# A change to a kernel

A Trainium2 kernel in Tile for eight cores. Each change is traced through the code before it is run; then its result is given, and at the end why.

## The inputs

From the reference program:

~~~python
D_MODEL = 2048
BATCH = 1
SEQ = 512
DEPTH = 1
CHUNK = 64
D_RNN = D_MODEL
LRU_HEADS = 8
LRU_BLOCK = D_RNN // LRU_HEADS
LRU_C = 8.0
CONV_W = 4
D_POOL = D_MODEL // 2
POOL_WINDOWS = (2, 4, 8, 16)
POOL_GROUPS = len(POOL_WINDOWS)
POOL_GW = D_POOL // POOL_GROUPS
N_BRANCH = 2
D_IN = 2 * D_RNN + D_POOL + N_BRANCH * D_MODEL
D_FF = 5632
FFN_CONV_W = 3
N_ADA = 6
EPS = 1e-6
kernel_name = "hybrid_rglru_pool_streaming_trunk"
_drawn_inputs = setup_float32
def setup_float32(seed: int = 0) -> dict:
    key = jax.random.key(0)
    ks = jax.random.split(key, 32)
    L, D = DEPTH, D_MODEL
    f32 = jnp.float32
    def nrm(k, shape, fan_in, mult=1.0):
        return jax.random.normal(k, shape, f32) * (mult * fan_in ** -0.5)
    def small(k, shape, s=0.02):
        return jax.random.normal(k, shape, f32) * s
    u = jax.random.uniform(ks[10], (L, D_RNN), f32, 0.9, 0.999)
    sig = u ** (1.0 / LRU_C)
    lam = jnp.log(sig) - jnp.log1p(-sig)
    return {
        "x": jax.random.normal(ks[0], (BATCH, SEQ, D), f32),
        "c": jax.random.normal(ks[1], (BATCH, D), f32),
        "ada_w": nrm(ks[2], (L, D, N_ADA * D), D, 0.5),
        "ada_b": small(ks[3], (L, N_ADA * D)),
        "norm_mix_g": 1.0 + small(ks[4], (L, D)),
        "w_in": nrm(ks[5], (L, D, D_IN), D),
        "b_in": small(ks[6], (L, D_IN)),
        "conv_w": nrm(ks[7], (L, CONV_W, D_RNN), CONV_W),
        "conv_b": small(ks[8], (L, D_RNN)),
        "lru_wa": nrm(ks[9], (L, LRU_HEADS, LRU_BLOCK, LRU_BLOCK), LRU_BLOCK),
        "lru_ba": small(ks[11], (L, D_RNN)),
        "lru_wx": nrm(ks[12], (L, LRU_HEADS, LRU_BLOCK, LRU_BLOCK), LRU_BLOCK),
        "lru_bx": small(ks[13], (L, D_RNN)),
        "lru_lambda": lam,
        "pool_w": nrm(ks[14], (L, POOL_GROUPS, POOL_GW, POOL_GW), POOL_GW),
        "pool_b": small(ks[15], (L, D_POOL)),
        "pool_scale": 1.0 + small(ks[16], (L, D_POOL), 0.1),
        "proj_a": nrm(ks[17], (L, D_RNN, D), D_RNN),
        "proj_b": nrm(ks[18], (L, D_POOL, D), D_POOL),
        "w_out": nrm(ks[19], (L, D, D), D),
        "norm_ffn_g": 1.0 + small(ks[20], (L, D)),
        "w_up": nrm(ks[21], (L, D, 2 * D_FF), D),
        "ffn_conv_w": nrm(ks[22], (L, FFN_CONV_W, 2 * D_FF), FFN_CONV_W),
        "ffn_conv_b": small(ks[23], (L, 2 * D_FF)),
        "w_down": nrm(ks[24], (L, D_FF, D), D_FF),
        "final_g": 1.0 + small(ks[25], (D,)),
    }
def setup_float32(seed=0):
    import zlib
    import numpy as np
    out = dict(_drawn_inputs(seed))
    spreads = {}
    factors = {'norm_mix_g': 8.0,
     'b_in': 4.934,
     'conv_b': 4.944,
     'lru_wa': 2.674,
     'lru_ba': 45.294,
     'lru_bx': 21.689,
     'pool_b': 22.136,
     'pool_scale': 3.803,
     'norm_ffn_g': 8.0,
     'ffn_conv_b': 8.0,
     'final_g': 2.718}
    for name, (base, spread) in spreads.items():
        noise = np.random.default_rng([zlib.crc32(name.encode()), seed]).standard_normal(out[name].shape)
        drawn = base * np.exp(spread * noise) if base else spread * noise
        out[name] = jnp.asarray(drawn.astype(out[name].dtype))
    for name, factor in factors.items():
        out[name] = (out[name] * factor).astype(out[name].dtype)
    return out
def setup_inputs():
    return {k: jnp.asarray(v).astype(jnp.bfloat16) for k, v in setup_float32(0).items()}
~~~

## The kernel

This version passes the check below.

~~~python
import numpy as np
import ml_dtypes
import concourse.bass as bass
import concourse.tile as tile
from concourse import mybir
AX = ("core_a", "core_b", "hbm")
ACT = mybir.ActivationFunctionType
ALU = mybir.AluOpType
BF = mybir.dt.bfloat16
F32 = mybir.dt.float32
GROUPS = [list(range(8))]
EPS = 1e-6
PE_ = mybir.EngineType.PE
POOL_ = mybir.EngineType.Pool
SP_ = mybir.EngineType.SP
ACT_ = mybir.EngineType.Activation
def input_shard_spec():
    return {
        "conv_w": (None, None, AX),
        "conv_b": (None, AX),
        "lru_wa": (None, AX, None, None),
        "lru_wx": (None, AX, None, None),
        "lru_ba": (None, AX),
        "lru_bx": (None, AX),
        "lru_lambda": (None, AX),
        "proj_a": (None, None, AX),
        "proj_b": (None, None, AX),
        "w_out": (None, None, AX),
        "norm_ffn_g": (None, AX),
        "pool_w": (None, ("core_a", "core_b"), None, "hbm"),
        "pool_b": (None, AX),
        "pool_scale": (None, AX),
        "w_down": (None, AX, None),
    }
def _tables():
    wins = [2, 4, 8, 16]
    pt = np.zeros((8, 128, 24), np.float32)
    for r in range(8):
        w = wins[r // 2]
        for l, lv in enumerate((1, 2, 4, 8)):
            pt[r, :, l] = 1.0 if w > lv else 0.0
        pt[r, :, 4] = 1.0 / w
        for t in range(16):
            pt[r, :, 8 + t] = w / min(t + 1, w)
    sel = np.zeros((128, 8, 128), np.float32)
    for R in range(8):
        for a in range(16):
            for cb in range(8):
                sel[R * 16 + a, cb, a * 8 + cb] = 1.0
    bo = np.zeros((128, 128), np.float32)
    for q in range(128):
        for s in range(128):
            bo[q, s] = 1.0 / 2048 if q // 8 == s // 8 else 0.0
    sel8 = np.zeros((8, 128), np.float32)
    for q in range(128):
        sel8[q % 8, q] = 1.0
    return pt, sel.reshape(128, 1024), bo, sel8
def kernel(tc, ins, outs):
    nc = tc.nc
    out = outs[0]
    pid = nc.partition_id()
    pt_np, sel_np, bo_np, sel8_np = _tables()
    bf = ml_dtypes.bfloat16
    d_pt = nc.inline_tensor(pt_np, name="pooltab")
    d_sel = nc.inline_tensor(sel_np.astype(bf), name="selbig")
    d_bo = nc.inline_tensor(bo_np, name="blockones")
    d_sel8 = nc.inline_tensor(sel8_np, name="sel8")
    d_id = nc.inline_tensor(np.eye(128, dtype=np.float32).astype(bf), name="ident")
    import contextlib
    es = contextlib.ExitStack()
    with es:
        cp = es.enter_context(tc.tile_pool(name="const", bufs=1))
        wp = es.enter_context(tc.tile_pool(name="wts", bufs=1))
        ap_ = es.enter_context(tc.tile_pool(name="acts", bufs=1))
        tp = es.enter_context(tc.tile_pool(name="tmp", bufs=2))
        wq = es.enter_context(tc.tile_pool(name="wq", bufs=9))
        pp = es.enter_context(tc.tile_pool(name="psum", bufs=8, space=bass.MemoryType.PSUM))
        def ps(dt=F32, w=512):
            return pp.tile([128, w], dt, tag="ps", name="ps")
        es.enter_context(tc.manual_schedule(engines={PE_, POOL_, SP_, ACT_}))
        xall = ap_.tile([128, 4, 2048], BF, name="xall", tag="R1")
        xn = [xall[:, t, :] for t in range(4)]
        c16 = cp.tile([16, 128], BF, name="c16")
        nc.sync.dma_start(out=c16[:], in_=ins["c"][0].rearrange("(r p) -> r p", p=128))
        nc.scalar.dma_start(out=xn[0], in_=ins["x"][0, 0:128, :])
        ident = cp.tile([128, 128], BF, name="ident")
        nc.sync.dma_start(out=ident[:], in_=d_id[:, :])
        nc.scalar.dma_start(out=xn[1], in_=ins["x"][0, 128:256, :])
        for t in (2, 3):
            nc.sync.dma_start(out=xn[t], in_=ins["x"][0, t * 128 : (t + 1) * 128, :])
        vg28 = cp.tile([28, 128], BF, name="vg28")
        nc.scalar.dma_start(out=vg28[0:16, :], in_=ins["norm_mix_g"][0].rearrange("(r p) -> r p", p=128))
        nc.scalar.dma_start(
            out=vg28[16:28, :],
            in_=ins["ada_b"][0].rearrange("(s c) -> s c", s=6)[:, bass.ds(pid * 256, 256)].rearrange("s (r p) -> s r p", p=128),
        )
        adav = ins["ada_w"][0].rearrange("(j p) (s c) -> p j s c", p=128, s=6)
        ada = {}
        def hold(dst, src):
            nc.vector.tensor_copy(dst, src)
        def ada_load(sg, split=1, gate=None, pool=None):
            t = (pool or wq).tile([128, 16, 256], BF, name=f"ada{sg}", tag="w8" if pool is None else "R0")
            q = 16 // split
            if gate is not None:
                hold(t[0:1, 0, 0:1], gate)
            for i in range(split):
                nc.sync.dma_start(
                    out=t[:, i * q : (i + 1) * q, :], in_=adav[:, i * q : (i + 1) * q, sg, bass.ds(pid * 256, 256)]
                )
            ada[sg] = t
        ada_load(1, 2)
        ada_load(0, 2)
        v2a = cp.tile([21, 128], BF, name="v2a")
        v2b = cp.tile([8, 128], BF, name="v2b")
        v3 = cp.tile([64, 128], BF, name="v3")
        nc.vector.memset(v3[:], 0.0)
        def rows(v2, eng, r0, n, src):
            eng.dma_start(out=v2[r0 : r0 + n, :], in_=src.rearrange("(r p) -> r p", p=128))
        b_in = ins["b_in"][0]
        nc.gpsimd.dma_start(out=v2a[0:8, :], in_=ins["conv_w"][0].rearrange("k (r p) -> (k r) p", p=128))
        rows(v2a, nc.gpsimd, 8, 2, ins["conv_b"][0])
        nc.gpsimd.dma_start(
            out=v2a[16:20, :],
            in_=b_in[0:4096].rearrange("(s c) -> s c", s=2)[:, bass.ds(pid * 256, 256)].rearrange("s (r p) -> s r p", p=128),
        )
        rows(v2a, nc.gpsimd, 20, 1, b_in[bass.ds(pid * 128 + 4096, 128)])
        rows(v2a, nc.gpsimd, 10, 2, ins["lru_ba"][0])
        rows(v2a, nc.gpsimd, 12, 2, ins["lru_bx"][0])
        rows(v2a, nc.gpsimd, 14, 2, ins["lru_lambda"][0])
        w_in = ins["w_in"][0].rearrange("(j p) c -> p j c", p=128)
        def wload(name, src, ncol, split=1, gate=None):
            t = wq.tile([128, 16, ncol], BF, name=name, tag="w8") if ncol == 256 else ap_.tile([128, 16, ncol], BF, name=name, tag="X")
            q = 16 // split
            for i in range(split):
                if gate is not None and i == split - 1:
                    hold(t[0:1, i * q, 0:1], gate)
                nc.sync.dma_start(out=t[:, i * q : (i + 1) * q, :], in_=src[:, i * q : (i + 1) * q, :])
            return t
        ones8 = cp.tile([8, 128], F32, name="ones8")
        nc.vector.memset(ones8[:], 1.0 / 2048)
        epst = cp.tile([128, 1], F32, name="epst")
        nc.vector.memset(epst[:], EPS)
        onesb = cp.tile([128, 1], BF, name="onesb")
        nc.vector.memset(onesb[:], 1.0)
        cact = cp.tile([16, 128], BF, name="cact")
        nc.scalar.activation(cact[:], c16[:], ACT.Silu)
        identf = cp.tile([128, 128], F32, name="identf")
        nc.vector.tensor_copy(identf[:], ident[:])
        pst = ps(BF)
        nc.tensor.transpose(pst[:, 0:16], cact[:], ident[0:16, 0:16])
        cT = cp.tile([128, 16], BF, name="cT")
        nc.vector.tensor_copy(cT[:], pst[:, 0:16])
        vg = cp.tile([128, 28], F32, name="vg")
        nc.tensor.transpose(pst[:, 16:44], vg28[:], ident[0:28, 0:28])
        nc.vector.tensor_copy(vg[:], pst[:, 16:44])
        hT = ap_.tile([128, 16, 512], BF, name="hT", tag="H")
        sst_ = []
        jnk = ap_.tile([128, 2, 2048], BF, name="jnk", tag="PT")
        def xnorm(t):
            junk = jnk[:, t % 2, :]
            ss = tp.tile([128, 1], F32, name="ssx", bufs=4)
            if t < 2:
                nc.vector.tensor_tensor_reduce(
                    out=junk, in0=xn[t], in1=xn[t], scale=1.0 / 2048, scalar=0.0, op0=ALU.mult, op1=ALU.add, accum_out=ss[:]
                )
            else:
                nc.scalar.activation(junk, xn[t], ACT.Square, scale=float(2048 ** -0.5), accum_out=ss[:])
            sst_.append(ss)
        def xnorm2(t):
            ss = sst_[t]
            rr = tp.tile([128, 1], F32, name="rrx")
            nc.scalar.activation(rr[:], ss[:], ACT.Sqrt, bias=epst[:])
            nc.vector.reciprocal(rr[:], rr[:])
            nc.vector.tensor_scalar(out=xn[t], in0=xn[t], scalar1=rr[:], scalar2=None, op0=ALU.mult)
        def xtrans(t):
            for q in range(4):
                p = ps(BF)
                for i in range(4):
                    j = q * 4 + i
                    nc.tensor.transpose(p[:, i * 128 : (i + 1) * 128], xn[t][:, j * 128 : (j + 1) * 128], ident[:])
                dst = hT[:, q * 4 : q * 4 + 4, t * 128 : (t + 1) * 128]
                src = p[:].rearrange("p (i f) -> p i f", i=4)
                if t >= 2 and q % 2:
                    nc.scalar.copy(dst, src)
                else:
                    nc.vector.tensor_copy(dst, src)
        xnorm(0)
        xnorm2(0)
        xnorm(1)
        xnorm2(1)
        xnorm(2)
        xnorm2(2)
        xnorm(3)
        xnorm2(3)
        xtrans(0)
        xtrans(1)
        def matvec(sg, dst):
            wt = ada[sg]
            p = [ps(), ps()]
            for j in range(16):
                for m in range(2):
                    nc.tensor.matmul(
                        p[m][:, 0:1], lhsT=wt[:, j, m * 128 : (m + 1) * 128], rhs=cT[:, j : j + 1],
                        start=(j == 0), stop=(j == 15),
                    )
            for m in range(2):
                nc.vector.tensor_add(dst[:, m : m + 1], p[m][:, 0:1], vg[:, 16 + 2 * sg + m : 17 + 2 * sg + m])
        modo = cp.tile([128, 6, 2], F32, name="modo")
        matvec(1, modo[:, 0, :])
        xtrans(2)
        matvec(0, modo[:, 1, :])
        xtrans(3)
        modall = ap_.tile([128, 8, 2, 2], F32, name="modall")
        with tc.collective(replica_groups=GROUPS, shared_outs=[modall[:]], sems=1) as cc:
            sm = cc.sems
            inc = cc.remote_dma_broadcast_einops(modall[:], modo[:, 0:2, :], remote_sem=sm[0], repeat="R p s m -> S p R s m")
            cc.wait_inc(sm[0], inc, acquire=[modall[:]])
        nc.gpsimd.dma_start(
            out=v2b[0:4, :],
            in_=b_in[5120:9216].rearrange("(s c) -> s c", s=2)[:, bass.ds(pid * 256, 256)].rearrange("s (r p) -> s r p", p=128),
        )
        rows(v2b, nc.gpsimd, 4, 2, ins["norm_ffn_g"][0])
        rows(v2b, nc.gpsimd, 6, 1, ins["pool_b"][0])
        rows(v2b, nc.gpsimd, 7, 1, ins["pool_scale"][0])
        pwo = wp.tile([128, 2, 128], BF, name="pwo")
        nc.gpsimd.dma_start(out=pwo[:], in_=ins["pool_w"][0, 0].rearrange("(j p) c -> p j c", p=128))
        xo = ap_.tile([128, 4, 256], BF, name="xo", tag="S0")
        nc.gpsimd.dma_start(
            out=xo[:], in_=ins["x"][0].rearrange("(t p) c -> p t c", p=128)[:, :, bass.ds(pid * 256, 256)]
        )
        fcw, fcb = ins["ffn_conv_w"][0], ins["ffn_conv_b"][0].rearrange("(k c) -> k c", k=1)
        for k0, src in ((0, fcw), (3, fcb)):
            nk = src.shape[0]
            for base, off in ((0, 0), (20, 5632)):
                nc.gpsimd.dma_start(
                    out=v3[base + k0 * 5 : base + (k0 + nk) * 5, :],
                    in_=src[:, bass.ds(pid * 704 + off, 640)].rearrange("k (r p) -> k r p", p=128),
                )
            nc.gpsimd.dma_start(
                out=v3[40 + k0 : 40 + k0 + nk, :].rearrange("k (h c) -> k h c", h=2),
                in_=src.rearrange("k (h c) -> k h c", h=2)[:, :, bass.ds(pid * 704 + 640, 64)],
            )
        selbig = cp.tile([128, 8, 128], BF, name="selbig")
        nc.gpsimd.dma_start(out=selbig[:], in_=d_sel[:, :].rearrange("p (c q) -> p c q", c=8))
        bo = cp.tile([128, 128], F32, name="bo")
        nc.gpsimd.dma_start(out=bo[:], in_=d_bo[:, :])
        sel8 = cp.tile([8, 128], F32, name="sel8")
        nc.gpsimd.dma_start(out=sel8[:], in_=d_sel8[:, :])
        fg8 = cp.tile([8, 256], BF, name="fg8")
        nc.gpsimd.dma_start(out=fg8[:], in_=ins["final_g"].rearrange("(r p) -> r p", p=256))
        w_xr = wload("w_xr", w_in[:, :, bass.ds(pid * 256, 256)], 256, split=2, gate=modo[0:1, 1, 0:1])
        wa = wp.tile([128, 2, 256], BF, name="wa")
        nc.sync.dma_start(out=wa[:], in_=ins["lru_wa"][0, 0].rearrange("(j p) c -> p j c", p=128))
        wx = wp.tile([128, 2, 256], BF, name="wx")
        nc.sync.dma_start(out=wx[:], in_=ins["lru_wx"][0, 0].rearrange("(j p) c -> p j c", p=128))
        pooltab = cp.tile([128, 24], F32, name="pooltab")
        nc.sync.dma_start(out=pooltab[:], in_=d_pt[bass.ds(pid, 1), :, :].rearrange("o p f -> (o p) f"))
        w_pl = wload("w_pl", w_in[:, :, bass.ds(pid * 128 + 4096, 128)], 128)
        w_g = wload("w_g", w_in[:, :, bass.ds(pid * 256 + 2048, 256)], 256)
        gs1 = cp.tile([128, 8, 2], F32, name="gs1")
        nc.vector.scalar_tensor_tensor(
            out=gs1[:], in0=modall[:, :, 0, :], scalar=1.0, in1=vg[:, 0:16].rearrange("p (r m) -> p r m", m=2),
            op0=ALU.add, op1=ALU.mult,
        )
        sh1 = modall[:, :, 1, :]
        for j in range(16):
            g1, b1 = gs1[:, j // 2, j % 2 : j % 2 + 1], sh1[:, j // 2, j % 2 : j % 2 + 1]
            if j in (9, 12, 15):
                nc.scalar.activation(hT[:, j, :], hT[:, j, :], ACT.Identity, bias=b1, scale=g1)
            else:
                nc.vector.tensor_scalar(out=hT[:, j, :], in0=hT[:, j, :], scalar1=g1, scalar2=b1, op0=ALU.mult, op1=ALU.add)
        def zt(wt, m):
            p = ps()
            for j in range(16):
                nc.tensor.matmul(
                    p[:], lhsT=wt[:, j, m * 128 : (m + 1) * 128], rhs=hT[:, j, :], start=(j == 0), stop=(j == 15)
                )
            return p
        pv = ps(BF)
        nc.tensor.transpose(pv[:, 0:21], v2a[:], ident[0:21, 0:21])
        va = cp.tile([128, 21], F32, name="va")
        nc.vector.tensor_copy(va[:], pv[:, 0:21])
        vb = cp.tile([128, 8], F32, name="vb")
        wuv = ins["w_up"][0].rearrange("(j p) c -> p j c", p=128)
        w_up = []
        def wup_load(i, gate=None):
            nj = 3 if i < 5 else 1
            t = wq.tile([128, 3, 1408], BF, name=f"w_up{i}", tag="w8")
            if gate is not None:
                hold(t[0:1, 0, 0:1], gate)
            for d0, s0, n in ((0, 0, 704), (768, 5632, 640), (704, 5632 + 640, 64)):
                nc.sync.dma_start(
                    out=t[:, 0:nj, d0 : d0 + n],
                    in_=wuv[:, i * 3 : i * 3 + nj, bass.ds(pid * 704 + s0, n)],
                )
            w_up.append(t)
        xrb = ap_.tile([128, 2, 512], BF, name="xrb", tag="S1")
        def xconv(m):
            p = zt(w_xr, m)
            xs = tp.tile([128, 515], F32, name="xs", tag="g2", bufs=10)
            nc.vector.memset(xs[:, 0:3], 0.0)
            nc.scalar.activation(xs[:, 3:515], p[:], ACT.Identity, bias=va[:, 16 + m : 17 + m])
            xr = tp.tile([128, 512], F32, name="xr", tag="g2", bufs=10)
            nc.vector.tensor_scalar(
                out=xr[:], in0=xs[:, 3:515], scalar1=va[:, 6 + m : 7 + m], scalar2=va[:, 8 + m : 9 + m],
                op0=ALU.mult, op1=ALU.add,
            )
            for k in (2, 1, 0):
                dst = xrb[:, m, :] if k == 0 else xr[:]
                nc.vector.scalar_tensor_tensor(
                    out=dst, in0=xs[:, k : k + 512], scalar=va[:, 2 * k + m : 1 + 2 * k + m], in1=xr[:],
                    op0=ALU.mult, op1=ALU.add,
                )
            return xs
        xs = xconv(0)
        w_ga = wload("w_ga", w_in[:, :, bass.ds(pid * 256 + 5120, 256)], 256, gate=xs[0:1, 3:4])
        xs = xconv(1)
        w_gb = wload("w_gb", w_in[:, :, bass.ds(pid * 256 + 7168, 256)], 256, gate=xs[0:1, 3:4])
        lam = va[:, 14:16]
        nl = cp.tile([128, 2], F32, name="nl")
        nl_a = cp.tile([128, 2], F32, name="nl_a")
        nc.scalar.activation(nl_a[:], lam, ACT.Abs)
        nc.scalar.activation(nl_a[:], nl_a[:], ACT.Exp, scale=-1.0)
        nc.vector.tensor_scalar_add(nl_a[:], nl_a[:], 1.0)
        nc.scalar.activation(nl_a[:], nl_a[:], ACT.Ln)
        nc.vector.tensor_scalar_min(nl[:], lam, 0.0)
        nc.vector.tensor_sub(nl[:], nl[:], nl_a[:])
        nl4 = cp.tile([128, 2], F32, name="nl4")
        nl8 = cp.tile([128, 2], F32, name="nl8")
        nln4 = cp.tile([128, 2], F32, name="nln4")
        nc.vector.tensor_scalar_mul(nl4[:], nl[:], 4.0)
        nc.vector.tensor_scalar_mul(nl8[:], nl[:], 8.0)
        nc.vector.tensor_scalar_mul(nln4[:], nl[:], -4.0)
        hb = cp.tile([128, 4], F32, name="hb")
        nc.vector.tensor_scalar_mul(hb[:], va[:, 10:14], 0.5)
        p = zt(w_pl, 0)
        xp = tp.tile([128, 528], F32, name="xp", tag="g2", bufs=10)
        xq = tp.tile([128, 528], F32, name="xq", tag="g2", bufs=10)
        x0 = tp.tile([128, 512], F32, name="x0", tag="g2", bufs=10)
        nc.vector.memset(xp[:, 0:16], 0.0)
        nc.vector.memset(xq[:, 0:16], 0.0)
        nc.scalar.activation(xp[:, 16:528], p[:], ACT.Identity, bias=va[:, 20:21])
        nc.scalar.activation(x0[:], p[:], ACT.Identity, bias=va[:, 20:21])
        ada_load(2, gate=x0[0:1, 0:1])
        a, b = xp, xq
        for l, lv in enumerate((1, 2, 4, 8)):
            nc.vector.scalar_tensor_tensor(
                out=b[:, 16:528], in0=a[:, 16 - lv : 528 - lv], scalar=pooltab[:, l : l + 1], in1=a[:, 16:528],
                op0=ALU.mult, op1=ALU.add,
            )
            a, b = b, a
        nc.vector.tensor_mul(a[:, 16:32], a[:, 16:32], pooltab[:, 8:24])
        pm = tp.tile([128, 512], BF, name="pm", tag="g2", bufs=10)
        nc.vector.scalar_tensor_tensor(
            out=pm[:], in0=a[:, 16:528], scalar=pooltab[:, 4:5], in1=x0[:], op0=ALU.mult, op1=ALU.subtract
        )
        ya_all = ap_.tile([128, 8, 2, 512], BF, name="ya_all", tag="R0")
        p_all = ap_.tile([128, 8, 512], BF, name="p_all", tag="PA")
        yb = ap_.tile([128, 8, 512], BF, name="yb", tag="X")
        with tc.collective(replica_groups=GROUPS, shared_outs=[ya_all[:], p_all[:], yb[:]], sems=3) as cc:
            sm = cc.sems
            inc = cc.remote_dma_broadcast_einops(p_all[:], pm[:], remote_sem=sm[1], repeat="R p t -> S p R t")
            cc.wait_inc(sm[1], inc, acquire=[p_all[:]])
            p2 = ap_.tile([128, 2, 512], BF, name="p2")
            lg = []
            for m in range(2):
                pr = ps()
                for k in range(2):
                    nc.tensor.matmul(pr[:], lhsT=wa[:, k, m * 128 : (m + 1) * 128], rhs=xrb[:, k, :], start=(k == 0), stop=(k == 1))
                pi = ps()
                for k in range(2):
                    nc.tensor.matmul(pi[:], lhsT=wx[:, k, m * 128 : (m + 1) * 128], rhs=xrb[:, k, :], start=(k == 0), stop=(k == 1))
                lg.append((pr, pi))
            hts = []
            lt = []
            for m in range(2):
                pr, pi = lg[m]
                rt = tp.tile([128, 512], F32, name="rt", tag="g2", bufs=10)
                it = tp.tile([128, 512], F32, name="it", tag="g2", bufs=10)
                nc.scalar.activation(rt[:], pr[:], ACT.Tanh, bias=hb[:, m : m + 1], scale=0.5)
                nc.scalar.activation(it[:], pi[:], ACT.Tanh, bias=hb[:, 2 + m : 3 + m], scale=0.5)
                if m == 0:
                    ada_load(4, gate=it[0:1, 0:1])
                    nc.sync.dma_start(out=p2[:], in_=p_all[:, bass.ds((pid // 2) * 2, 2), :])
                else:
                    w_pbt = wq.tile([128, 8, 256], BF, name="w_pb", tag="w8")
                    w_pb = w_pbt[:]
                    hold(w_pb[0:1, 0, 0:1], it[0:1, 0:1])
                    nc.sync.dma_start(out=w_pb, in_=ins["proj_b"][0].rearrange("(j p) c -> p j c", p=128))
                    w_pa = wload("w_pa", ins["proj_a"][0].rearrange("(j p) c -> p j c", p=128), 256)
                at = tp.tile([128, 512], F32, name="at", tag="g2", bufs=10)
                e2 = tp.tile([128, 512], F32, name="e2", tag="g2", bufs=10)
                nc.scalar.activation(at[:], rt[:], ACT.Exp, scale=nl4[:, m : m + 1], bias=nl4[:, m : m + 1])
                nc.scalar.activation(e2[:], rt[:], ACT.Exp, scale=nl8[:, m : m + 1], bias=nl8[:, m : m + 1])
                nc.scalar.activation(rt[:], rt[:], ACT.Tanh, scale=nln4[:, m : m + 1], bias=nln4[:, m : m + 1])
                nc.vector.scalar_tensor_tensor(out=e2[:], in0=e2[:], scalar=1.0, in1=rt[:], op0=ALU.add, op1=ALU.mult)
                nc.vector.scalar_tensor_tensor(out=it[:], in0=it[:], scalar=1.0, in1=xrb[:, m, :], op0=ALU.add, op1=ALU.mult)
                lt.append((at, e2, it))
            for at, e2, it in lt:
                nc.scalar.activation(e2[:], e2[:], ACT.Sqrt, scale=0.25)
                nc.vector.tensor_mul(it[:], it[:], e2[:])
                ht = tp.tile([128, 512], F32, name="ht", tag="g2", bufs=10)
                nc.vector.tensor_tensor_scan(out=ht[:], data0=at[:], data1=it[:], initial=0.0, op0=ALU.mult, op1=ALU.add)
                hts.append(ht)
            gl = ap_.tile([128, 2, 512], BF, name="gl", tag="S2")
            ya = ap_.tile([128, 2, 512], BF, name="ya", tag="S3")
            for m in range(2):
                p = zt(w_g, m)
                nc.scalar.activation(gl[:, m, :], p[:], ACT.Gelu_apprx_tanh, bias=va[:, 18 + m : 19 + m])
            for m in range(2):
                nc.vector.tensor_mul(ya[:, m, :], hts[m][:], gl[:, m, :])
            inc = cc.remote_dma_broadcast_einops(ya_all[:], ya[:], remote_sem=sm[0], repeat="R p m t -> S p R m t")
            cc.wait_inc(sm[0], inc, acquire=[ya_all[:]])
            pv = ps(BF)
            nc.tensor.transpose(pv[:, 0:8], v2b[:], ident[0:8, 0:8])
            nc.vector.tensor_copy(vb[:], pv[:, 0:8])
            hg = cp.tile([128, 4], F32, name="hg")
            nc.vector.tensor_scalar_mul(hg[:], vb[:, 0:4], 0.5)
            ga = ap_.tile([128, 2, 512], BF, name="ga")
            gb = ap_.tile([128, 2, 512], BF, name="gb")
            def gate(i, wt, gt):
                for m in range(2):
                    p = zt(wt, m)
                    nc.scalar.activation(gt[:, m, :], p[:], ACT.Tanh, bias=hg[:, 2 * i + m : 2 * i + m + 1], scale=0.5)
            xoT = ap_.tile([128, 2, 512], BF, name="xoT")
            for m in range(2):
                p = ps(BF)
                for t in range(4):
                    nc.tensor.transpose(p[:, t * 128 : (t + 1) * 128], xo[:, t, m * 128 : (m + 1) * 128], ident[:])
                nc.vector.tensor_copy(xoT[:, m, :], p[:])
            gate(0, w_ga, ga)
            w_o = wload("w_o", ins["w_out"][0].rearrange("(j p) c -> p j c", p=128), 256, gate=ga[0:1, 1, 0:1])
            ada_load(3)
            pbs = cp.tile([128, 1], F32, name="pbs")
            nc.vector.tensor_mul(pbs[:], vb[:, 6:7], vb[:, 7:8])
            p = ps()
            for k in range(2):
                nc.tensor.matmul(p[:], lhsT=pwo[:, k, :], rhs=p2[:, k, :], start=(k == 0), stop=(k == 1))
            ybo = tp.tile([128, 512], BF, name="ybo", tag="g2", bufs=10)
            nc.vector.tensor_scalar(out=ybo[:], in0=p[:], scalar1=vb[:, 7:8], scalar2=pbs[:], op0=ALU.mult, op1=ALU.add)
            inc = cc.remote_dma_broadcast_einops(yb[:], ybo[:], remote_sem=sm[2], repeat="R p t -> S p R t")
            cc.wait_inc(sm[2], inc, acquire=[yb[:]])
        mgA = ap_.tile([128, 2, 8, 2, 256], BF, name="mgA", tag="R1")
        mgh = [mgA[:, 0], mgA[:, 1]]
        x2A = ap_.tile([128, 8, 2, 288], BF, name="x2A", tag="PT")
        x2B = ap_.tile([128, 8, 2, 256], BF, name="x2B", tag="PA")
        x2h = [x2A[:, :, :, 0:256], x2B[:]]
        sst = ap_.tile([8, 2, 256], F32, name="sst", tag="S0")
        ssh = [sst[:, h, :] for h in range(2)]
        m_sh2 = ap_.tile([128, 8, 2], F32, name="m_sh2")
        m_gt2 = ap_.tile([128, 8, 2], F32, name="m_gt2")
        col3 = tc.collective(
            replica_groups=GROUPS,
            shared_outs=[mgA[:], x2h[0], x2B[:], ssh[0], ssh[1], m_sh2[:], m_gt2[:]],
            sems=8,
        )
        cc = col3.__enter__()
        sm = cc.sems
        gate(1, w_gb, gb)
        wup_load(0)
        matvec(2, modo[:, 2, :])
        matvec(4, modo[:, 3, :])
        mc = cp.tile([128, 2], F32, name="mc")
        nc.vector.tensor_scalar_mul(mc[:], modo[:, 2, :], 0.5)
        gs2 = cp.tile([128, 2], F32, name="gs2")
        nc.vector.scalar_tensor_tensor(
            out=gs2[:], in0=modo[:, 3, :], scalar=1.0, in1=vb[:, 4:6], op0=ALU.add, op1=ALU.mult
        )
        x2b = ap_.tile([128, 2, 512], BF, name="x2b", tag="S3")
        rbt = ap_.tile([128, 2, 256], F32, name="rbt", tag="S1")
        rbs = [rbt[:, h, :] for h in range(2)]
        def wd_load(i):
            t = wq.tile([128, 2, 2048], BF, name=f"w_d{i}", tag="w8")
            nc.sync.dma_start(
                out=t[:, 0, :] if i == 2 else t[:],
                in_=ins["w_down"][0, 512:640, :] if i == 2
                else ins["w_down"][0, i * 256 : (i + 1) * 256, :].rearrange("(j p) c -> p j c", p=128),
            )
            if i == 2:
                nc.sync.dma_start(out=t[0:64, 1, :], in_=ins["w_down"][0, 640:704, :])
            return t
        for h in range(2):
            mg = tp.tile([128, 2, 256], BF, name="mg", tag="g2", bufs=10)
            hs = slice(h * 256, (h + 1) * 256)
            for m in range(2):
                pb = ps()
                for j in range(8):
                    nc.tensor.matmul(pb[:, 0:256], lhsT=w_pb[:, j, m * 128 : (m + 1) * 128], rhs=yb[:, j, hs], start=(j == 0), stop=(j == 7))
                tb = tp.tile([128, 256], F32, name="tb", tag="g2", bufs=10)
                nc.vector.scalar_tensor_tensor(out=tb[:], in0=gb[:, m, hs], scalar=1.0, in1=pb[:, 0:256], op0=ALU.add, op1=ALU.mult)
                if m == 0 and h == 1:
                    wup_load(1, tb[0:1, 0:1])
                pa = ps()
                for j in range(16):
                    nc.tensor.matmul(
                        pa[:, 0:256], lhsT=w_pa[:, j, m * 128 : (m + 1) * 128], rhs=ya_all[:, j // 2, j % 2, hs],
                        start=(j == 0), stop=(j == 15),
                    )
                ta = tp.tile([128, 256], F32, name="ta", tag="g2", bufs=10)
                nc.vector.scalar_tensor_tensor(out=ta[:], in0=ga[:, m, hs], scalar=1.0, in1=pa[:, 0:256], op0=ALU.add, op1=ALU.mult)
                nc.vector.tensor_add(mg[:, m, :], ta[:], tb[:])
            inc = cc.remote_dma_broadcast_einops(mgh[h], mg[:], remote_sem=sm[h], repeat="R p m t -> S p R m t")
            cc.wait_inc(sm[h], inc, acquire=[mgh[h]])
            if h == 0:
                matvec(3, modo[:, 4, :])
                inc = cc.remote_dma_broadcast_einops(m_sh2[:], modo[:, 4, :], remote_sem=sm[6], repeat="R p f -> S p R f")
                cc.wait_inc(sm[6], inc, acquire=[m_sh2[:]])
                for c in range(2):
                    nc.vector.tensor_copy(x2A[:, :, :, 256 + c], m_sh2[:])
        def wout(h, mid=None):
            hs = slice(h * 256, (h + 1) * 256)
            x2g = tp.tile([128, 2, 256], BF, name="x2g", tag="g2", bufs=10)
            x2s = tp.tile([128, 2, 256], BF, name="x2s", tag="g2", bufs=10)
            for m in range(2):
                p = ps()
                for j in range(16):
                    nc.tensor.matmul(
                        p[:, 0:256], lhsT=w_o[:, j, m * 128 : (m + 1) * 128], rhs=mgh[h][:, j // 2, j % 2, :],
                        start=(j == 0), stop=(j == 15),
                    )
                nc.vector.scalar_tensor_tensor(
                    out=x2b[:, m, hs], in0=p[:, 0:256], scalar=mc[:, m : m + 1], in1=xoT[:, m, hs], op0=ALU.mult, op1=ALU.add
                )
                nc.vector.tensor_scalar(
                    out=x2g[:, m, :], in0=x2b[:, m, hs], scalar1=gs2[:, m : m + 1], scalar2=None, op0=ALU.mult
                )
                nc.scalar.activation(x2s[:, m, :], x2b[:, m, hs], ACT.Square)
                if m == 0 and mid is not None:
                    mid()
            inc = cc.remote_dma_broadcast_einops(x2h[h], x2g[:], remote_sem=sm[2 + h], repeat="R p m t -> S p R m t")
            cc.wait_inc(sm[2 + h], inc, acquire=[x2h[h]])
            return x2s
        def sumsq(h, x2s):
            p = ps()
            for m in range(2):
                nc.tensor.matmul(p[0:1, 0:256], lhsT=onesb[:], rhs=x2s[:, m, :], start=(m == 0), stop=(m == 1))
            ssr = tp.tile([1, 256], F32, name="ssr", tag="g2", bufs=10)
            nc.vector.tensor_copy(ssr[:], p[0:1, 0:256])
            if h == 0:
                wup_load(2, ssr[0:1, 0:1])
            else:
                wup_load(3, ssr[0:1, 0:1])
                wup_load(4)
                wup_load(5)
            inc2 = cc.remote_dma_broadcast_einops(ssh[h], ssr[:], remote_sem=sm[4 + h], repeat="R p f -> S (R p) f")
            cc.wait_inc(sm[4 + h], inc2, acquire=[ssh[h]])
        def rstd(h):
            p = ps()
            nc.tensor.matmul(p[:, 0:256], lhsT=ones8[:], rhs=ssh[h], start=True, stop=True)
            nc.scalar.activation(rbs[h], p[:, 0:256], ACT.Sqrt, bias=epst[:])
            nc.vector.reciprocal(rbs[h], rbs[h])
        xsA = wout(0)
        xsB = wout(1, lambda: sumsq(0, xsA))
        vf = cp.tile([128, 64], F32, name="vf")
        p = ps(BF)
        nc.tensor.transpose(p[:, 0:64], v3[:], ident[0:64, 0:64])
        nc.vector.tensor_copy(vf[:], p[:, 0:64])
        vw = cp.tile([128, 4, 11], F32, name="vw")
        nc.vector.tensor_copy(vw[:, :, 0:5], vf[:, 0:20].rearrange("p (k i) -> p k i", i=5))
        nc.vector.tensor_copy(vw[:, :, 5:10], vf[:, 20:40].rearrange("p (k i) -> p k i", i=5))
        nc.vector.tensor_copy(vw[:, :, 10], vf[:, 40:44])
        sumw = cp.tile([128, 11], F32, name="sumw")
        nc.vector.tensor_add(sumw[:], vw[:, 0, :], vw[:, 1, :])
        nc.vector.tensor_add(sumw[:], sumw[:], vw[:, 2, :])
        cbB = cp.tile([128, 11], F32, name="cbB")
        hal = cp.tile([128, 11, 2], F32, name="hal")
        u = ap_.tile([128, 6, 512], BF, name="u", tag="X")
        gt2b = cp.tile([128, 256], F32, name="gt2b")
        fgb = cp.tile([128, 256], F32, name="fgb")
        ov = out[0].rearrange("(t k) d -> t (k d)", t=4).rearrange("t (r q f) -> q t r f", r=8, q=128)
        def up_w(i, j):
            if i < 5:
                return w_up[j // 3][:, j % 3, i * 128 : (i + 1) * 128]
            if i < 10:
                return w_up[j // 3][:, j % 3, 768 + (i - 5) * 128 : 768 + (i - 4) * 128]
            return w_up[j // 3][:, j % 3, 640:768]
        def up_mm(p, i, h, j):
            n = 258 if h == 0 else 256
            xt = x2A if h == 0 else x2B
            nc.tensor.matmul(p[:, 0:n], lhsT=up_w(i, j), rhs=xt[:, j // 2, j % 2, 0:n], start=(j == 0), stop=(j == 15))
        def up_st(p, i, h):
            st = tp.tile([128, 258], F32, name="sup", tag="g2", bufs=10)
            if h == 0:
                nc.vector.tensor_scalar(out=st[:, 0:2], in0=p[:, 256:258], scalar1=-1.0, scalar2=None, op0=ALU.mult)
                nc.vector.scalar_tensor_tensor(
                    out=cbB[:, i : i + 1], in0=p[:, 256:257], scalar=sumw[:, i : i + 1], in1=vw[:, 3, i : i + 1],
                    op0=ALU.mult, op1=ALU.add,
                )
            else:
                nc.vector.tensor_copy(st[:, 0:2], hal[:, i, :])
            nc.vector.tensor_mul(st[:, 2:258], p[:, 0:256], rbs[h])
            if h == 0:
                nc.scalar.copy(hal[:, i, :], st[:, 256:258])
            return st
        def up_ev(p, i, h, st=None):
            if st is None:
                st = up_st(p, i, h)
            y = tp.tile([128, 256], F32, name="ycv", tag="g2", bufs=10)
            nc.scalar.activation(y[:], st[:, 2:258], ACT.Identity, bias=cbB[:, i : i + 1], scale=vw[:, 2, i : i + 1])
            for k in (1, 0):
                nc.vector.scalar_tensor_tensor(
                    out=y[:], in0=st[:, k : k + 256], scalar=vw[:, k, i : i + 1], in1=y[:], op0=ALU.mult, op1=ALU.add
                )
            return y
        def up(i, h):
            p = ps()
            for j in range(16):
                up_mm(p, i, h, j)
            return up_ev(p, i, h)
        def up_pair(i, h, pp2=None):
            hs = slice(h * 256, (h + 1) * 256)
            if pp2 is not None:
                y = up_ev(None, i, h, pp2[0])
            else:
                y = up(i, h) if i < 5 else up(10, h)
            sl = tp.tile([128, 256], F32, name="sl", tag="g2", bufs=10)
            if i < 5:
                nc.scalar.activation(sl[:], y[:], ACT.Silu)
                yl = up(5 + i, h) if pp2 is None else up_ev(None, 5 + i, h, pp2[1])
                nc.vector.tensor_mul(u[:, i, hs], sl[:], yl[:])
            else:
                nc.scalar.activation(sl[0:64, :], y[0:64, :], ACT.Silu)
                nc.vector.tensor_mul(u[0:64, 5, hs], sl[0:64, :], y[64:128, :])
        grp = [(ps(), ps()) for _ in range(3)]
        for j0 in range(0, 16, 3):
            if j0 == 3:
                sumsq(1, xsB)
            if j0 == 6:
                rstd(0)
            if j0 == 9:
                rstd(1)
            for i in range(3):
                for k in range(2):
                    for j in range(j0, min(j0 + 3, 16)):
                        up_mm(grp[i][k], i + 5 * k, 0, j)
        ada_load(5, pool=ap_, gate=rbs[1][0:1, 0:1])
        w_d = [wd_load(i) for i in range(3)]
        sts = [(up_st(grp[i][0], i, 0), up_st(grp[i][1], i + 5, 0)) for i in range(3)]
        for i in range(3):
            up_pair(i, 0, sts[i])
        up_pair(3, 0)
        x2n = ap_.tile([128, 4, 256], BF, name="x2n", tag="S2")
        for t2 in range(2):
            p = ps(BF)
            for t in (2 * t2, 2 * t2 + 1):
                for m in range(2):
                    c0 = (t % 2) * 256 + m * 128
                    nc.tensor.transpose(p[:, c0 : c0 + 128], x2b[:, m, t * 128 : (t + 1) * 128], ident[:])
            nc.scalar.copy(x2n[:, 2 * t2 : 2 * t2 + 2, :], p[:].rearrange("p (t c) -> p t c", t=2))
        up_pair(4, 0)
        up_pair(5, 0)
        matvec(5, modo[:, 5, :])
        inc = cc.remote_dma_broadcast_einops(m_gt2[:], modo[:, 5, :], remote_sem=sm[7], repeat="R p f -> S p R f")
        cc.wait_inc(sm[7], inc, acquire=[m_gt2[:]])
        col3.__exit__(None, None, None)
        x2r = ap_.tile([128, 4, 256], BF, name="x2r")
        rs_all = ap_.tile([128, 3, 256], BF, name="rs_all")
        ptl = ap_.tile([128, 2, 2048], BF, name="ptl", tag="PT")
        flg = ap_.tile([8, 4, 8], BF, name="flg")
        parts = ap_.tile([128, 3, 2048], BF, name="parts", tag="R0")
        fin = ap_.tile([128, 4, 8, 256], BF, name="fin", tag="R1")
        with tc.collective(replica_groups=GROUPS, shared_outs=[x2r[:], rs_all[:], ptl[:], fin[:], flg[:]], shared_ins=[parts[:]], sems=17) as cc:
            sm = cc.sems
            def down_mm(pn, t, n, i):
                kp = 128 if i < 5 else 64
                nc.tensor.matmul(
                    pn[:], lhsT=u[0:kp, i, t * 128 : (t + 1) * 128], rhs=w_d[i // 2][0:kp, i % 2, n * 512 : (n + 1) * 512],
                    start=(i == 0), stop=(i == 5),
                )
            def evac(part, n, pn):
                if n % 2:
                    nc.scalar.copy(part[:, n * 512 : (n + 1) * 512], pn[:])
                else:
                    nc.vector.tensor_copy(part[:, n * 512 : (n + 1) * 512], pn[:])
            def rs_send(part, t, sem):
                inc = cc.remote_dma_broadcast_einops(
                    flg[:, t, :], part[0:1, :].rearrange("p (n f) -> p n f", n=8)[:, :, 0], remote_sem=sm[(5, 13, 14)[t]], repeat="R p f -> S (R p) f"
                )
                cc.wait_inc(sm[(5, 13, 14)[t]], inc, acquire=[flg[:, t, :], part])
                inc = cc.remote_dma_broadcast_einops(
                    rs_all[:, t, :], part, remote_sem=sem, reduce="R (S a) (c f) -> S (a c) f", op=ALU.add, sizes={"c": 8},
                )
                cc.wait_inc(sem, inc, acquire=[rs_all[:, t, :]], acquire_for_writing=[part])
            def rs_send3(c0, c1, sem):
                inc = cc.remote_dma_broadcast_einops(
                    ptl[:, 1, c0:c1], ptl[:, 0, c0:c1], remote_sem=sem, rearrange="R (S a) f -> S (R a) f"
                )
                cc.wait_inc(sem, inc, acquire=[ptl[:, 1, c0:c1]])
            def rsum3():
                p = ps()
                for cb in range(8):
                    nc.tensor.matmul(
                        p[:, 0:256], lhsT=selbig[:, cb, :], rhs=ptl[:, 1, cb * 256 : (cb + 1) * 256],
                        start=(cb == 0), stop=(cb == 7),
                    )
                return p[:, 0:256]
            def down(t):
                pn = [ps() for _ in range(4)]
                for i in range(6):
                    for n in range(4):
                        down_mm(pn[n], t, n, i)
                part = parts[:, t, :]
                for n in range(4):
                    evac(part, n, pn[n])
                rs_send(part, t, sm[1 + t])
            def fnorm1(t, src=None):
                y = tp.tile([128, 256], F32, name="yfin", tag="g2", bufs=10)
                nc.vector.tensor_mul(y[:], rs_all[:, t, :] if src is None else src, gt2b[:])
                nc.vector.tensor_add(y[:], y[:], x2r[:, t, :])
                jk = tp.tile([128, 256], F32, name="jk", tag="g2", bufs=10)
                ss = tp.tile([128, 1], F32, name="ssf")
                nc.scalar.activation(jk[:], y[:], ACT.Square, accum_out=ss[:])
                return y, ss
            def fnorm2(t, y, ss, split=False):
                p2 = ps()
                nc.tensor.matmul(p2[:, 0:1], lhsT=bo[:], rhs=ss[:], start=True, stop=True)
                rr = tp.tile([128, 1], F32, name="rrf")
                nc.scalar.activation(rr[:], p2[:, 0:1], ACT.Sqrt, bias=epst[:])
                nc.vector.reciprocal(rr[:], rr[:])
                yo = tp.tile([128, 256], BF, name="yo", tag="g2", bufs=10)
                nc.vector.scalar_tensor_tensor(out=yo[:], in0=y[:], scalar=rr[:], in1=fgb[:], op0=ALU.mult, op1=ALU.mult)
                if split:
                    for z, (q0, sem) in enumerate(((0, sm[9 + t]), (64, sm[16]))):
                        inc = cc.remote_dma_broadcast_einops(
                            fin[q0 : q0 + 64, t, :, :], yo[q0 : q0 + 64, :], remote_sem=sem, repeat="R q f -> S q R f"
                        )
                        cc.wait_inc(sem, inc, acquire=[fin[q0 : q0 + 64, t, :, :]])
                    nc.sync.dma_start(out=ov[0:64, t], in_=fin[0:64, t])
                    nc.scalar.dma_start(out=ov[64:128, t], in_=fin[64:128, t])
                    return
                inc = cc.remote_dma_broadcast_einops(fin[:, t, :, :], yo[:], remote_sem=sm[9 + t], repeat="R q f -> S q R f")
                cc.wait_inc(sm[9 + t], inc, acquire=[fin[:, t, :, :]])
                nc.sync.dma_start(out=ov[:, t], in_=fin[:, t])
            inc = cc.remote_dma_broadcast_einops(x2r[:], x2n[:], remote_sem=sm[0], rearrange="R (S a) t f -> S (a R) t f")
            cc.wait_inc(sm[0], inc, acquire=[x2r[:]])
            gtr = cp.tile([8, 256], F32, name="gtr")
            fg8f = tp.tile([8, 256], F32, name="fg8f", tag="g2", bufs=10)
            nc.vector.tensor_copy(fg8f[:], fg8[:])
            up_pair(0, 1)
            p = ps()
            for m in range(2):
                nc.tensor.transpose(p[0:8, m * 128 : (m + 1) * 128], m_gt2[:, :, m], identf[:])
            nc.vector.tensor_copy(gtr[:], p[0:8, 0:256])
            up_pair(1, 1)
            down(0)
            down(1)
            p = ps()
            nc.tensor.matmul(p[:, 0:256], lhsT=sel8[:], rhs=gtr[:], start=True, stop=True)
            nc.tensor.matmul(p[:, 256:512], lhsT=sel8[:], rhs=fg8f[:], start=True, stop=True)
            nc.vector.tensor_copy(gt2b[:], p[:, 0:256])
            nc.vector.tensor_copy(fgb[:], p[:, 256:512])
            up_pair(2, 1)
            up_pair(3, 1)
            f0 = fnorm1(0)
            up_pair(4, 1)
            fnorm2(0, *f0)
            f1 = fnorm1(1)
            up_pair(5, 1)
            dum = cp.tile([128, 1], F32, name="dum")
            nc.scalar.activation(dum[:], epst[:], ACT.Sqrt)
            down(2)
            fnorm2(1, *f1)
            part = ptl[:, 0, :]
            for n in range(4):
                if n < 3:
                    pn = ps()
                    for i in range(6):
                        down_mm(pn, 3, n, i)
                    (nc.scalar.copy if n == 1 else nc.vector.tensor_copy)(part[:, n * 512 : (n + 1) * 512], pn[:])
                    rs_send3(n * 512, (n + 1) * 512, sm[(4, 6, 7)[n]])
                else:
                    for q in range(2):
                        pn = ps()
                        c0 = 1536 + q * 256
                        for i in range(6):
                            kp = 128 if i < 5 else 64
                            nc.tensor.matmul(
                                pn[:, 0:256], lhsT=u[0:kp, i, 384:512], rhs=w_d[i // 2][0:kp, i % 2, c0 : c0 + 256],
                                start=(i == 0), stop=(i == 5),
                            )
                        (nc.vector.tensor_copy if q else nc.scalar.copy)(part[:, c0 : c0 + 256], pn[:, 0:256])
                        rs_send3(c0, c0 + 256, sm[(8, 15)[q]])
            f2 = fnorm1(2)
            fnorm2(2, *f2)
            f3 = fnorm1(3, rsum3())
            fnorm2(3, *f3, split=True)
~~~

## The check

Each version is built for the chip and then run in the instruction-level simulator with its race detector on. The run must end, and the outputs must be finite and agree with the reference within bounds. A version can fail by a data race, a semaphore race, a deadlock, NaN or inf, wrong values, a read of memory that it has not written, or a refusal by the build. The simulator fills memory that was never written with NaN and refuses most reads of bytes that still belong to an earlier tile. Tile gives a tile its slot at its first write; tiles of one tag take their slots in the order in which the code first writes them, while other ready work may be reordered; a deadlock over slots is found when the kernel is built.

## Change 1, to the kernel above

~~~diff
--- before.py
+++ after.py
@@ -654,12 +654,13 @@
         cc.wait_inc(sm[7], inc, acquire=[m_gt2[:]])
         col3.__exit__(None, None, None)
         x2r = ap_.tile([128, 4, 256], BF, name="x2r")
-        rs_all = ap_.tile([128, 3, 256], BF, name="rs_all")
+        rs_all = ap_.tile([128, 2, 256], BF, name="rs_all")
+        ptb = ap_.tile([128, 2, 2048], BF, name="ptb", tag="R0b")
         ptl = ap_.tile([128, 2, 2048], BF, name="ptl", tag="PT")
         flg = ap_.tile([8, 4, 8], BF, name="flg")
-        parts = ap_.tile([128, 3, 2048], BF, name="parts", tag="R0")
+        parts = ap_.tile([128, 2, 2048], BF, name="parts", tag="R0")
         fin = ap_.tile([128, 4, 8, 256], BF, name="fin", tag="R1")
-        with tc.collective(replica_groups=GROUPS, shared_outs=[x2r[:], rs_all[:], ptl[:], fin[:], flg[:]], shared_ins=[parts[:]], sems=17) as cc:
+        with tc.collective(replica_groups=GROUPS, shared_outs=[x2r[:], rs_all[:], ptl[:], ptb[:], fin[:], flg[:]], shared_ins=[parts[:]], sems=17) as cc:
             sm = cc.sems
             def down_mm(pn, t, n, i):
                 kp = 128 if i < 5 else 64
@@ -681,16 +682,16 @@
                     rs_all[:, t, :], part, remote_sem=sem, reduce="R (S a) (c f) -> S (a c) f", op=ALU.add, sizes={"c": 8},
                 )
                 cc.wait_inc(sem, inc, acquire=[rs_all[:, t, :]], acquire_for_writing=[part])
-            def rs_send3(c0, c1, sem):
+            def rs_send3(pt, c0, c1, sem):
                 inc = cc.remote_dma_broadcast_einops(
-                    ptl[:, 1, c0:c1], ptl[:, 0, c0:c1], remote_sem=sem, rearrange="R (S a) f -> S (R a) f"
-                )
-                cc.wait_inc(sem, inc, acquire=[ptl[:, 1, c0:c1]])
-            def rsum3():
+                    pt[:, 1, c0:c1], pt[:, 0, c0:c1], remote_sem=sem, rearrange="R (S a) f -> S (R a) f"
+                )
+                cc.wait_inc(sem, inc, acquire=[pt[:, 1, c0:c1]])
+            def rsum3(pt):
                 p = ps()
                 for cb in range(8):
                     nc.tensor.matmul(
-                        p[:, 0:256], lhsT=selbig[:, cb, :], rhs=ptl[:, 1, cb * 256 : (cb + 1) * 256],
+                        p[:, 0:256], lhsT=selbig[:, cb, :], rhs=pt[:, 1, cb * 256 : (cb + 1) * 256],
                         start=(cb == 0), stop=(cb == 7),
                     )
                 return p[:, 0:256]
@@ -699,10 +700,13 @@
                 for i in range(6):
                     for n in range(4):
                         down_mm(pn[n], t, n, i)
-                part = parts[:, t, :]
+                part = parts[:, t, :] if t < 2 else ptb[:, 0, :]
                 for n in range(4):
                     evac(part, n, pn[n])
-                rs_send(part, t, sm[1 + t])
+                if t < 2:
+                    rs_send(part, t, sm[1 + t])
+                else:
+                    rs_send3(ptb, 0, 2048, sm[3])
             def fnorm1(t, src=None):
                 y = tp.tile([128, 256], F32, name="yfin", tag="g2", bufs=10)
                 nc.vector.tensor_mul(y[:], rs_all[:, t, :] if src is None else src, gt2b[:])
@@ -728,6 +732,8 @@
                     nc.sync.dma_start(out=ov[0:64, t], in_=fin[0:64, t])
                     nc.scalar.dma_start(out=ov[64:128, t], in_=fin[64:128, t])
                     return
+                return yo
+            def send(t, yo):
                 inc = cc.remote_dma_broadcast_einops(fin[:, t, :, :], yo[:], remote_sem=sm[9 + t], repeat="R q f -> S q R f")
                 cc.wait_inc(sm[9 + t], inc, acquire=[fin[:, t, :, :]])
                 nc.sync.dma_start(out=ov[:, t], in_=fin[:, t])
@@ -741,25 +747,25 @@
             for m in range(2):
                 nc.tensor.transpose(p[0:8, m * 128 : (m + 1) * 128], m_gt2[:, :, m], identf[:])
             nc.vector.tensor_copy(gtr[:], p[0:8, 0:256])
-            up_pair(1, 1)
             down(0)
             down(1)
+            up_pair(1, 1)
             p = ps()
             nc.tensor.matmul(p[:, 0:256], lhsT=sel8[:], rhs=gtr[:], start=True, stop=True)
             nc.tensor.matmul(p[:, 256:512], lhsT=sel8[:], rhs=fg8f[:], start=True, stop=True)
             nc.vector.tensor_copy(gt2b[:], p[:, 0:256])
             nc.vector.tensor_copy(fgb[:], p[:, 256:512])
             up_pair(2, 1)
+            f0 = fnorm1(0)
             up_pair(3, 1)
-            f0 = fnorm1(0)
+            send(0, fnorm2(0, *f0))
+            f1 = fnorm1(1)
             up_pair(4, 1)
-            fnorm2(0, *f0)
-            f1 = fnorm1(1)
+            send(1, fnorm2(1, *f1))
             up_pair(5, 1)
             dum = cp.tile([128, 1], F32, name="dum")
             nc.scalar.activation(dum[:], epst[:], ACT.Sqrt)
             down(2)
-            fnorm2(1, *f1)
             part = ptl[:, 0, :]
             for n in range(4):
                 if n < 3:
@@ -767,7 +773,7 @@
                     for i in range(6):
                         down_mm(pn, 3, n, i)
                     (nc.scalar.copy if n == 1 else nc.vector.tensor_copy)(part[:, n * 512 : (n + 1) * 512], pn[:])
-                    rs_send3(n * 512, (n + 1) * 512, sm[(4, 6, 7)[n]])
+                    rs_send3(ptl, n * 512, (n + 1) * 512, sm[(4, 6, 7)[n]])
                 else:
                     for q in range(2):
                         pn = ps()
@@ -779,8 +785,11 @@
                                 start=(i == 0), stop=(i == 5),
                             )
                         (nc.vector.tensor_copy if q else nc.scalar.copy)(part[:, c0 : c0 + 256], pn[:, 0:256])
-                        rs_send3(c0, c0 + 256, sm[(8, 15)[q]])
-            f2 = fnorm1(2)
-            fnorm2(2, *f2)
-            f3 = fnorm1(3, rsum3())
+                        rs_send3(ptl, c0, c0 + 256, sm[(8, 15)[q]])
+                if n == 1:
+                    f2 = fnorm1(2, rsum3(ptb))
+                if n == 2:
+                    yo2 = fnorm2(2, *f2)
+            send(2, yo2)
+            f3 = fnorm1(3, rsum3(ptl))
             fnorm2(3, *f3, split=True)
~~~

### Trace

1. The diff, hunk by hunk.
   - `rs_all` goes from [128, 3, 256] to [128, 2, 256]. `parts` goes from 3 to 2 rows under tag R0. `ptb` [128, 2, 2048] BF is new in `ap_` under the new tag "R0b", and it joins `shared_outs`.
   - `rs_send3` and `rsum3` take the tile as a parameter.
   - `down(2)` evacuates to `ptb[:, 0, :]` and sends with `rs_send3(ptb, 0, 2048, sm[3])`. `sm[14]` and `flg[:, 2]` go unused.
   - `fnorm2` returns `yo`; `send(t, yo)` carries the broadcast into `fin` and the store.
   - `up_pair(1, 1)` moves after `down(1)`; `fnorm1(0)`, `fnorm2(0)`, `fnorm1(1)` and `fnorm2(1)` move earlier.
   - The tail passes `ptl` or `ptb`; `fnorm1(2)` runs after n == 1, `fnorm2(2)` after n == 2, and its send after the loop.

2. Row counts. Does anything still index row 2 of `rs_all` or `parts`? `down(2)` picks `ptb[:, 0, :]` through `if t < 2`. `fnorm1(2, rsum3(ptb))` has a source, so `rs_all[:, t, :] if src is None else src` never evaluates row 2. Rows 0 and 1 are written by `rs_send`. No index leaves its tile.

3. Who writes `ptb`? `evac(part, n, pn[n])` writes columns n*512 to (n+1)*512 for n = 0..3, so all 2048 columns of half 0. The send with "R (S a) f -> S (R a) f" puts 16 rows from each of 8 ranks into half 1, 128 partitions in all, and `acquire=[pt[:, 1, c0:c1]]` precedes the matmul read. `rsum3` reads cb*256 for cb = 0..7, which covers 2048. Row R*16+a with block cb goes to a*8+cb, the same "(a c)" layout as the reduce gave. The values are right.

4. Semaphores. Does a second increment reach `sm[3]`? `down(0)` uses `sm[1]`, `down(1)` uses `sm[2]`, and `down(2)` uses `sm[3]` once. The `ptl` sends use 4, 6, 7, 8, 15; `fin` uses 9, 10, 11, 12 and 16; `flg` uses 5 and 13. Each index serves one transfer.

5. The moved `up_pair(1, 1)`. Does `down(0)` or `down(1)` need it? They read `u` columns 0:128 and 128:256, produced with h = 0 by the six pairs before the collective. `up_pair(1, 1)` writes columns 256:512. `down(2)` follows `up_pair(5, 1)`. Nothing is read early.

6. The moved norms. `gt2b` and `fgb` are copied before `up_pair(2, 1)`, so `fnorm1(0)` has them. In g2, from f0's `y` to its last use there are `y`, `jk`, five tiles of `up_pair(3, 1)` and `yo`: eight against ten bufs. f1 spans `up_pair(4, 1)` the same way. For f2, `y`, `jk` and `yo2` are three, with no g2 tile made in the n == 3 trip. `ssf` has two bufs and each one is consumed before a third is made. No slot cycle appears.

7. Tail order. Could PE stall forever at `rsum3(ptb)`? It waits on the arrival of data sent after `down(2)`, and every core issues that send before n = 0. The n == 2 matmuls come later and feed nothing that it needs. `fnorm2(2)` needs `ss` from the Square before it. The chain runs forward. In `fnorm1`, `src` is PSUM and `gt2b` is SBUF, so there is one PSUM tensor input, as the Trainium skill allows for VectorE.

8. Space. Does shrinking `parts` pay for `ptb`? Tag R0 is sized to its largest tile, `ya_all`: 8*2*512*2 = 16384 bytes, so R0 does not shrink. `ptb` adds 2*2048*2 = 8192; `rs_all` gives back 512. Growth is 7680, which calls for a full sum.

9. Per-partition bytes, small tiles padded to 32.
   - `wq`: the largest tile is `w_up`, 3*1408*2 = 8448; times 9 is 76032.
   - `tp`: g2 is 528*4 = 2112, times 10 = 21120; `ssx` 128; `rrx`, `ssf`, `rrf` 64 each. Total 21440.
   - `wp`: 1024 + 1024 + 512 = 2560.
   - `ap_`: R1, H, R0 at 16384 each = 49152; PT (`x2A`) 9216; X 8192; PA 8192; S0, S1, S2, S3 at 2048 = 8192; `p2`, `ga`, `gb`, `xoT`, `x2r` at 2048 = 10240; `modall` 128; `m_sh2` and `m_gt2` 128; `flg` 64; `rs_all` 1024; `ptb` 8192. Total 102720.
   - `cp`: six of 256 (`c16`, `ident`, `vg28`, `v2a`, `v2b`, `v3`) 1536; `cact` and `vf` 512; `ones8`, `identf`, `bo`, `sel8`, `fg8` 2560; `selbig` 2048; `gt2b`, `fgb`, `gtr` 3072; `vw` 192; `vg` 128; `pooltab`, `va`, `hal` 288; `modo`, `gs1`, `sumw`, `cbB` 256; fifteen of 32 (`epst`, `onesb`, `cT`, `vb`, five `nl` tiles, `hb`, `hg`, `pbs`, `mc`, `gs2`, `dum`) 480. Total 11072.
   - Sum: 76032 + 21440 + 2560 + 102720 + 11072 = 213824.

10. The limit. The Trainium skill's SBUF page gives 224 KiB active less 16 KiB of DMA-descriptor scratch, about 208 KiB: 212992 bytes. The new total is 832 over. Is the padding the whole excess? It amounts to about 700 bytes, so even the unpadded total is about 130 over. The version before stood at 206144, about 6.7 KiB under, which agrees with its building. All five pools are entered on one ExitStack and stay open to the end, so no pool gives bytes back to `ptb`.

11. Weighing. The data movement, semaphores, slots and dependences of the change close. The one finding is certain on any schedule if the limit is 208 KiB: the separate tag "R0b" keeps R0 at 16384 and adds 8192 that do not fit. The margin is small and the page says "about", so some doubt remains. The forecast is that the build finds no space for the pools.

Verdict before the run: the build refuses it (chance of passing: 25 in 100).

### Result

The version was refused by the build.

~~~text
ValueError: Not enough space for pool "wq" with 74.25 kb per partition, max_allocated=0 in MemoryType.SB. There was 73.28125 kb per partition left
Pool allocated at kernel.py:84
~~~

## Trying a fix

Steps 8 to 10 found it. The 74.25 kb is step 9's 76032 for `wq`; 73.28125 kb is 75040, so 992 bytes are missing, near step 10's 832. The repair must house `ptb` in existing space: tag H's 16384 bytes are idle after `gate(1, w_gb, gb)`.

~~~diff
--- before.py
+++ after.py
@@ -656,5 +656,5 @@
         x2r = ap_.tile([128, 4, 256], BF, name="x2r")
         rs_all = ap_.tile([128, 2, 256], BF, name="rs_all")
-        ptb = ap_.tile([128, 2, 2048], BF, name="ptb", tag="R0b")
+        ptb = ap_.tile([128, 2, 2048], BF, name="ptb", tag="H")
         ptl = ap_.tile([128, 2, 2048], BF, name="ptl", tag="PT")
         flg = ap_.tile([8, 4, 8], BF, name="flg")
~~~

`ptb` needs 8192 bytes and `hT` already sizes H at 16384, so the total falls by 8192: 83232 bytes remain for a `wq` of 76032, 7200 spare. The new risk is reuse of `hT`'s slot as a shared output, but its last reads, in `gate(1, w_gb, gb)`, precede the final collective by a whole phase. A slot cycle or a race in the moved tail could still have been hidden by the refusal; steps 4, 6 and 7 make that unlikely. Chance of passing: 85 in 100.

The patched version passed the check.

The pass confirms that `ptb` fits under tag H and that no slot cycle or race shows in the moved tail; the patched version was not run on a chip. The patch cures the fault and keeps every part of the change. It gives up only the private slot: `ptb` now waits for the last reads of `hT`. The 8192 bytes of tag R0 that `parts` leaves free could serve too, for example if `parts` and `ptb` were slices of one tile. Nor did the repair have to use an existing slot, as the try says: freeing 992 bytes elsewhere would also let the pools fit.

## Why change 1 failed

The deciding rule is the language's: tiles of one tag share slots sized to the largest tile, and each tag has its own. A new tag therefore adds its full size for as long as the pool is open, while a smaller tile in an old tag returns nothing unless it was the largest. Before the change no extra tag existed: all three rows of `parts` lay inside the 16384 bytes that `ya_all` already set for R0.

On a chip. The build refuses this version, so no program exists and nothing reaches a chip.

The trace in hindsight. The forecast was right. Steps 8 and 9 decided it: R0 keeps its size, "R0b" is nearly all growth, and step 9's figure for `wq` matches the message.

Step 10 is false in its margins. "832 over" is 992 by the message. "about 130 over" without padding becomes 290, since padding comes to 702. "6.7 KiB under" for the earlier version becomes 6688 bytes, 6.53 KiB.

Recounting step 9 tile by tile gives its 213824 again. The 160 bytes between 832 and 992 are therefore either in something the printed tiles do not show or in a limit of 212832 rather than 212992; the message does not say which. The patched version leaves 7200 bytes by the message's figures, so its pass does not fix the exact limit either. It does bear out steps 4, 6 and 7, which found semaphores, g2 slots and the tail order in good order before any version with this tail had been built.

To carry over. When a buffer moves out of a shared tag into a new one, check whether it was the old tag's largest tile; if not, the old slot keeps its size and the new tag's bytes are all growth. The build then names the pool that no longer fits, here the last SBUF pool entered, even if that pool did not change.
